# A change to a kernel

A Trainium2 kernel in Tile. Each change is traced through the code before it is run; then its result is given, and at the end why.

## The reference

~~~python
import jax, jax.numpy as jnp
from jax import lax
import numpy as np
D_MODEL = 4096
BATCH = 1
SEQ = 256
DEPTH = 1
N_BRANCHES = 2
POOL_WIDTH = D_MODEL // 2
CONV_WIDTH = D_MODEL // 2
POOL_WINDOWS = (2, 4, 8, 16)
N_POOL_GROUPS = len(POOL_WINDOWS)
POOL_GROUP_DIM = POOL_WIDTH // N_POOL_GROUPS
CONV_K = 3
NORM_EPS = 1e-6
SPLIT_SIZES = (POOL_WIDTH, POOL_WIDTH, CONV_WIDTH, CONV_WIDTH, CONV_WIDTH, CONV_WIDTH,
               N_BRANCHES * D_MODEL)
PROJ_WIDTH = sum(SPLIT_SIZES)
SPLIT_POINTS = tuple(int(v) for v in np.cumsum(SPLIT_SIZES)[:-1])
kernel_name = "hybrid_pool_shortconv_gated_merge"
def rmsnorm(x, w):
    xf = x.astype(jnp.float32)
    y = xf * lax.rsqrt(jnp.mean(xf * xf, axis=-1, keepdims=True) + NORM_EPS)
    return (y * w.astype(jnp.float32)).astype(x.dtype)
def causal_multiscale_pool(u, pool_w, pool_scale):
    b, s, _ = u.shape
    ug = u.reshape(b, s, N_POOL_GROUPS, POOL_GROUP_DIM).astype(jnp.float32)
    cs = lax.cumsum(ug, axis=1)
    cs_pad = jnp.concatenate([jnp.zeros((b, 1, N_POOL_GROUPS, POOL_GROUP_DIM), jnp.float32), cs], axis=1)
    t1 = jnp.arange(1, s + 1, dtype=jnp.float32)
    pooled = []
    for g, w in enumerate(POOL_WINDOWS):
        upper = cs_pad[:, 1:, g]
        lower = jnp.concatenate([jnp.zeros((b, w - 1, POOL_GROUP_DIM), jnp.float32),
                                 cs_pad[:, : s + 1 - w, g]], axis=1)
        count = jnp.minimum(t1, jnp.float32(w))[None, :, None]
        pooled.append((upper - lower) / count - ug[:, :, g])
    pooled = jnp.stack(pooled, axis=2).astype(u.dtype)
    mixed = jnp.einsum('bsgc,gcd->bsgd', pooled, pool_w)
    return mixed.reshape(b, s, POOL_WIDTH) * pool_scale
def causal_gated_shortconv(u, b_gate, c_gate, conv_w, conv_b):
    s = u.shape[1]
    v = c_gate * u
    vpad = jnp.pad(v, ((0, 0), (CONV_K - 1, 0), (0, 0)))
    y = conv_b + sum(conv_w[k] * vpad[:, k:k + s] for k in range(CONV_K))
    return b_gate * y
def setup_inputs(seed: int = 0) -> dict:
    key = jax.random.key(seed)
    ks = jax.random.split(key, 11)
    d = D_MODEL
    x = jax.random.normal(ks[0], (BATCH, SEQ, d), jnp.float32)
    norm_w = 1.0 + 0.02 * jax.random.normal(ks[1], (DEPTH, d), jnp.float32)
    w_in = jax.random.normal(ks[2], (DEPTH, d, PROJ_WIDTH), jnp.float32) * d ** -0.5
    pool_w = jax.random.normal(ks[3], (DEPTH, N_POOL_GROUPS, POOL_GROUP_DIM, POOL_GROUP_DIM), jnp.float32) * POOL_GROUP_DIM ** -0.5
    pool_scale = 1.0 + 0.1 * jax.random.normal(ks[4], (DEPTH, POOL_WIDTH), jnp.float32)
    conv_w = jax.random.normal(ks[5], (DEPTH, CONV_K, CONV_WIDTH), jnp.float32) * CONV_K ** -0.5
    conv_b = 0.02 * jax.random.normal(ks[6], (DEPTH, CONV_WIDTH), jnp.float32)
    gate_b = 0.02 * jax.random.normal(ks[7], (DEPTH, N_BRANCHES, d), jnp.float32)
    w_branch = jax.random.normal(ks[8], (DEPTH, N_BRANCHES, POOL_WIDTH, d), jnp.float32) * POOL_WIDTH ** -0.5
    w_out = jax.random.normal(ks[9], (DEPTH, d, d), jnp.float32) * d ** -0.5
    final_norm_w = 1.0 + 0.02 * jax.random.normal(ks[10], (d,), jnp.float32)
    return {"x": x, "norm_w": norm_w, "w_in": w_in, "pool_w": pool_w,
            "pool_scale": pool_scale, "conv_w": conv_w, "conv_b": conv_b,
            "gate_b": gate_b, "w_branch": w_branch, "w_out": w_out,
            "final_norm_w": final_norm_w}
def reference(x, norm_w, w_in, pool_w, pool_scale, conv_w, conv_b, gate_b, w_branch, w_out, final_norm_w):
    b, s, d = x.shape
    for l in range(DEPTH):
        h = rmsnorm(x, norm_w[l])
        proj = jnp.einsum('bsd,de->bse', h, w_in[l])
        u_p, z_p, u_c, b_c, c_c, z_c, g_logit = jnp.split(proj, SPLIT_POINTS, axis=-1)
        y_pool = causal_multiscale_pool(u_p, pool_w[l], pool_scale[l]) * jax.nn.silu(z_p)
        y_conv = causal_gated_shortconv(u_c, b_c, c_c, conv_w[l], conv_b[l]) * jax.nn.silu(z_c)
        ys = jnp.stack([y_pool, y_conv], axis=2)
        br = jnp.einsum('bsnc,ncd->bsnd', ys, w_branch[l])
        gates = jax.nn.sigmoid(g_logit.reshape(b, s, N_BRANCHES, d) + gate_b[l])
        merged = jnp.sum(gates * br, axis=2)
        x = x + jnp.einsum('bsd,de->bse', merged, w_out[l])
    return rmsnorm(x, final_norm_w)
_drawn_inputs = setup_inputs
def setup_inputs(seed=0):
    import zlib
    import numpy as np
    out = dict(_drawn_inputs(seed))
    spreads = {}
    factors = {'norm_w': 3.857, 'conv_b': 40.237, 'gate_b': 8.0, 'final_norm_w': 8.125, 'pool_scale': 8.0}
    for name, (base, spread) in spreads.items():
        noise = np.random.default_rng([zlib.crc32(name.encode()), seed]).standard_normal(out[name].shape)
        drawn = base * np.exp(spread * noise) if base else spread * noise
        out[name] = __import__('jax').numpy.asarray(drawn.astype(out[name].dtype))
    for name, factor in factors.items():
        out[name] = (out[name] * factor).astype(out[name].dtype)
    return out
~~~

## The kernel

This version passes the check below. Parts that the changes do not touch are left out, as marked.

~~~python
from collections import deque
from contextlib import ExitStack
import concourse.bass as bass
import concourse.tile as tile
from concourse import mybir
from concourse.masks import make_identity
from concourse._compat import with_exitstack
F32 = mybir.dt.float32
F32R = mybir.dt.float32r
BF16 = mybir.dt.bfloat16
AF = mybir.ActivationFunctionType
ALU = mybir.AluOpType
P = 128
T = 256
D = 4096
HALF = D // 2
NU = 1024
NH = 512
EPS = 1e-6
WINDOWS = (2, 4, 8, 16)
KB = 256
NP_X, NS_X = 10, 6
NP_Y, NS_Y = 6, 2
RING = 60
NRAW = 3
AHEAD = 3
TICK = 6
WARM = 10
TAIL = 3
@with_exitstack
def hybrid_block(ctx: ExitStack, tc: tile.TileContext, x, norm_w, w_in, pool_w, pool_scale,
# ... lines 32 to 36 left out
    def act(dst, src, func=AF.Copy, **kw):
        return pin(nc.scalar.activation(dst, src, func, **kw))
    def tt(dst, a, b, op):
        return pin(nc.vector.tensor_tensor(out=dst, in0=a, in1=b, op=op))
    def mul(dst, a, b):
        return tt(dst, a, b, ALU.mult)
    def add(dst, a, b):
        return tt(dst, a, b, ALU.add)
    def sub(dst, a, b):
        return tt(dst, a, b, ALU.subtract)
    def stt(dst, a, s, b, op0, op1, **kw):
        return pin(nc.vector.scalar_tensor_tensor(out=dst, in0=a, scalar=s, in1=b, op0=op0, op1=op1, **kw))
    def load(dst, src):
        return pin(nc.sync.dma_start(dst, src))
    def move(dst, src):
        return pin(nc.gpsimd.dma_start(dst, src))
    const = ctx.enter_context(tc.tile_pool(name="const", bufs=1))
    PSUM = bass.MemoryType.PSUM
    psum = ctx.enter_context(tc.tile_pool(name="psum", bufs=1, space=PSUM))
    dram = ctx.enter_context(tc.tile_pool(name="dram", bufs=1, space=bass.MemoryType.DRAM))
    def sb(name, shape, dt=F32):
        return const.tile(shape, dt, name=name)
# ... lines 59 to 61 left out
    R = sb("R", [P, 2, NU])
    E = sb("E", [P, 2, NU])
    Y = sb("Y", [P, 2, NU])
    V = sb("V", [P, 2, NH])
# ... lines 66 to 73 left out
    PE0 = psum.tile([P, 2, NH], F32, name="sums0")
    PE1 = [psum.tile([P, NH], F32, name=f"sums1{n}") for n in range(2)]
    PF = [psum.tile([P, NH], F32, name=f"shared{i}") for i in range(4)]
    gates_d = dram.tile([2, 4, P, 2, NU], F32, name="gates_d")
    y_d = dram.tile([2, 2, P, 4, 2, T], F32, name="y_d")
    m_d = dram.tile([4, P, 4, 2, T], F32, name="m_d")
    z_d = dram.tile([2, P, 2, NU], F32, name="z_d")
    o_d = dram.tile([3, P, 2, NU], F32, name="o_d")
    xrows = xf.rearrange("(t p) d -> p t d", p=P)
    xhome = (R, E, Y, R)
    def xs(a, b, t=None):
        q = xhome[a // NU]
        s = slice(a % NU, (b - 1) % NU + 1)
        return q[:, :, s] if t is None else q[:, t, s]
    def load_x(a, b, queue=None):
        pin((queue or nc.sync).dma_start(xs(a, b), xrows[:, :, a:b]))
    opening = ExitStack()
    ctx.enter_context(opening)
    op = opening.enter_context(tc.tile_pool(name="opening", bufs=1))
# ... lines 93 to 95 left out
    def p_slot(i):
        return arena[:, 4 * KB * i:4 * KB * (i + 1)].rearrange("p (a k t c) -> p a k t c", a=2, k=2, t=2)
    def s_slot(i):
        o = 4 * KB * NP_X + 7 * KB * i
        return arena[:, o:o + 7 * KB].rearrange("p (a o c) -> p a o c", a=2, o=7)
    def sp_slot(i):
        o = 4 * KB * NP_X + 7 * KB * i
        return arena[:, o:o + 4 * KB].rearrange("p (a k t c) -> p a k t c", a=2, k=2, t=2)
    Q3, Q5, Q6, Q7, A12, A22, A11, A21 = range(8)
    class Operand:
        def __init__(self, kind, view, region):
            self.kind, self.view, self.region = kind, view, region
            self.ready = False
    busy = {}
    class Ring:
        def __init__(self, size):
            self.size, self.head, self.live = size, 0, []
        def alloc(self, n):
            at = self.head if self.head + n <= self.size else 0
            for a, m, _ in self.live:
                if at < a + m and a < at + n:
                    return None
            if at == 0 and self.head + n > self.size and any(a >= self.head for a, _, _ in self.live):
                return None
            block = [at, n, False]
            self.live.append(block)
            self.head = at + n
            return block
        def release(self, block):
            block[2] = True
            while self.live and self.live[0][2]:
                self.live.pop(0)
    rg = Ring(RING)
    def piece(block, off, n):
        o = (block[0] + off) * KB
        return ring[:, o:o + n * KB]
    class Step:
        def __init__(self, unit, kind, src=None, op=None, **kw):
            self.unit, self.kind, self.src, self.op = unit, kind, src, op
            self.__dict__.update(kw)
            self.raw = None
            self.pre = []
        def micros(self):
            r = None if self.src is None else self.raw
            def both(block):
                self.h = piece(block, 0, 8).rearrange("p (k n) -> p k n", k=2)
                self.l = piece(block, 8, 8).rearrange("p (k n) -> p k n", k=2)
                self.block = block
                q = r.rearrange("p (k n) -> p k n", k=2)
                if self is steps[0]:
                    for k in range(2):
                        act(self.h[:, k], q[:, k])
                        sub(self.l[:, k], q[:, k], self.h[:, k].bitcast(F32))
                else:
                    act(self.h, q)
                    sub(self.l, q, self.h.bitcast(F32))
            if self.kind in "PN":
                return self.pre + [(16, None, both)]
            if self.kind == "S":
                q = r.rearrange("p (i n) -> p i n", i=4)
                tv = V
                def sums(_):
                    add(tv, q[:, 0:1].to_broadcast([P, 2, NH]), q[:, 1:3])
                def direct(block):
                    self.bd = block
                    self.dh = piece(block, 0, 6).rearrange("p (i n) -> p i n", i=3)
                    self.dl = piece(block, 6, 6).rearrange("p (i n) -> p i n", i=3)
                    act(self.dh, q[:, 1:4])
                    add(q[:, 0], tv[:, 0], q[:, 2])
                    sub(self.dl, q[:, 1:4], self.dh.bitcast(F32))
                    add(q[:, 1], q[:, 0], q[:, 3])
                def t13(block):
                    self.b13 = block
                    self.h13 = piece(block, 0, 4).rearrange("p (i n) -> p i n", i=2)
                    self.l13 = piece(block, 4, 4).rearrange("p (i n) -> p i n", i=2)
                    act(self.h13, tv)
                    sub(self.l13, tv, self.h13.bitcast(F32))
                def t24(block):
                    self.b24 = block
                    self.h24 = piece(block, 0, 4).rearrange("p (i n) -> p i n", i=2)
                    self.l24 = piece(block, 4, 4).rearrange("p (i n) -> p i n", i=2)
                    act(self.h24, q[:, 0:2])
                    sub(self.l24, q[:, 0:2], self.h24.bitcast(F32))
                return self.pre + [(0, None, sums), (12, None, direct), (8, None, t13), (8, None, t24)]
            if self.kind == "B":
                def parts(block):
                    self.block = block
                    self.h = piece(block, 0, 8).rearrange("p (t n) -> p t n", t=2)
                    self.l = piece(block, 8, 8).rearrange("p (t n) -> p t n", t=2)
                    act(self.h, R)
                    sub(self.l, R, self.h.bitcast(F32))
                return [(16, lambda: self.unit.flags.get("base"), parts)]
            if self.kind == "M":
                g = self.g
                e = E.rearrange("p a n -> p (a n)")[:, g * 1024:(g + 1) * 1024].rearrange(
                    "p (k t) -> p k t", k=4)
                def weights(block):
                    self.bw = block
                    self.h = piece(block, 0, 8).rearrange("p (k n) -> p k n", k=4)
                    self.l = piece(block, 8, 8).rearrange("p (k n) -> p k n", k=4)
                    q = r.rearrange("p (k n) -> p k n", k=4)
                    act(self.h, q)
                    sub(self.l, q, self.h.bitcast(F32))
                def pooled(block):
                    self.ba = block
                    self.ah = piece(block, 0, 4).rearrange("p (k t) -> p k t", k=4)
                    self.al = piece(block, 4, 4).rearrange("p (k t) -> p k t", k=4)
                    act(self.ah, e)
                    sub(self.al, e, self.ah.bitcast(F32))
                return [(16, None, weights), (8, lambda: self.unit.flags.get(f"pooled{g}"), pooled)]
        def groups(self):
            gs = []
            if self is steps[0]:
                for k in range(2):
                    for i in range(3):
                        for t in range(2):
                            for n in range(2):
                                cs = slice(n * NH, (n + 1) * NH)
                                ah, al = self.op.standing(k, t)
                                h, l = self.h[:, k, cs], self.l[:, k, cs]
                                gs.append([("E", t, n), [((ah, h), (al, h), (ah, l))[i]], None])
                gs[-1][2] = [self.block]
            elif self.kind in "PN":
                for t in self.toks:
                    for n in self.halves:
                        cs = slice(n * NH, (n + 1) * NH)
                        mm = {"E": [], "F": []}
                        for k in range(2):
                            ah, al = self.op.standing(k, t)
                            h, l = self.h[:, k, cs], self.l[:, k, cs]
                            mm["F" if self.kind == "N" and k == 0 else "E"] += [(ah, h), (ah, l), (al, h)]
                        gs += [[(b, t, n), mm[b], None] for b in "FE" if mm[b]]
                if self.final:
                    gs[-1][2] = [self.block]
            elif self.kind == "S":
                prods = {"M1": (A11, self.dh, self.dl, 0, ("F", 0, 0)),
                         "N3": (Q3, self.dh, self.dl, 1, ("E", 0, 0)),
                         "M2": (A12, self.dh, self.dl, 2, ("E", 0, 1)),
                         "N5": (Q5, self.h13, self.l13, 0, ("F", 0, 1)),
                         "N7": (Q7, self.h13, self.l13, 1, ("F", 1, 0)),
                         "N6": (Q6, self.h24, self.l24, 0, ("F", 1, 1)),
                         "N4": (A22, self.h24, self.l24, 1, ("E", 1, 1))}
                order = ("N3", "M2", "N4", "M1", "N5", "N7", "N6") if self.closing else (
                    "M1", "N3", "M2", "N5", "N7", "N6", "N4")
                v = self.op.view
                left = {id(self.bd): [self.bd, 3], id(self.b13): [self.b13, 2], id(self.b24): [self.b24, 2]}
                which = {"M1": self.bd, "N3": self.bd, "M2": self.bd, "N5": self.b13, "N7": self.b13,
                         "N6": self.b24, "N4": self.b24}
                for nm in order:
                    o, h, l, i, bank = prods[nm]
                    mm = [(v[:, 0, o], h[:, i]), (v[:, 0, o], l[:, i]), (v[:, 1, o], h[:, i])]
                    e = left[id(which[nm])]
                    e[1] -= 1
                    gs.append([bank, mm, [e[0]] if e[1] == 0 else None])
            return gs
    class Unit:
        def __init__(self, name, src, seq, ops, epi, scaled=False, before=None, dst=None):
            self.name, self.scaled, self.before, self.epi, self.dst = name, scaled, before, epi, dst or R
            self.flags = {}
            self.steps = []
            for kind, i in seq:
                if kind in "PSN":
                    self.steps.append(Step(self, kind, src(i).rearrange("(k p) n -> p k n", p=P), ops[i],
                                           toks=(0, 1), halves=(0, 1), final=True, closing=False))
                elif kind == "B":
                    self.steps.append(Step(self, "B", band=i))
                elif kind == "M":
                    self.steps.append(Step(self, "M", pw[i].rearrange("(k p) n -> p k n", p=P), g=i % 2))
            self.s = any(st.kind == "S" for st in self.steps)
            self.n = any(st.kind == "N" for st in self.steps)
            main = [st for st in self.steps if st.kind in "PSN"]
            if main[-1].kind == "S":
                main[-1].closing = True
            self.total, self.seen = {}, {}
            for st in main:
                if st.kind in "PN":
                    for t in range(2):
                        for n in range(2):
                            for k in "FE":
                                b = (k, t, n)
                                more = (6 if k == "E" else 0) if st.kind == "P" else 3
                                self.total[b] = self.total.get(b, 0) + more
                else:
                    for b in (("F", 0, 0), ("E", 0, 0), ("E", 0, 1), ("F", 0, 1), ("F", 1, 0), ("F", 1, 1),
                              ("E", 1, 1)):
                        self.total[b] = self.total.get(b, 0) + 3
        def closed(self, *banks):
            return all(self.seen.get(b, 0) == self.total.get(b, 0) for b in banks)
    SHARED = [("F", t, n) for t in range(2) for n in range(2)]
    def bank_of(b):
        kind, t, n = b
        return PF[2 * t + n] if kind == "F" else PE1[n] if t else PE0[:, n]
    def shared(i):
        return PF[i]
    def evacuate(u, t):
        dst = E if u.s or u.n else u.dst
        kw = dict(scale=rin[:, t:t + 1]) if u.scaled else {}
        if t == 0:
            act(dst[:, t], PE0.rearrange("p n c -> p (n c)"), **kw)
        else:
            for n in range(2):
                act(dst[:, t, n * NH:(n + 1) * NH], PE1[n], **kw)
    def join(u):
        u.flags["joined"] = True
        def q(t, n):
            return u.dst[:, t, n * NH:(n + 1) * NH]
        act(q(0, 1), shared(0))
        add(q(1, 0), q(0, 1), shared(3))
        add(q(1, 1), q(1, 0), shared(2))
        sub(q(0, 0), shared(1), q(1, 0))
        sub(q(1, 0), q(0, 0), shared(2))
    def combine(u):
# ... lines 308 to 316 left out
        u.flags["base"] = True
    def transposes(src, done):
        items = []
        for j in range(4):
            def f(j=j):
                for i in range(2):
                    for t in range(2):
                        c = (2 * j + i) * P
                        pin(nc.tensor.transpose(shared(j)[:, i * T + t * P:i * T + (t + 1) * P],
                                                src[:, t, c:c + P], ident))
                done(j)
            items.append(f)
        return items
    def pairs(items):
        return [lambda a=a, b=b: (a(), b()) for a, b in zip(items[::2], items[1::2])]
    def put(dst, src):
        for k in range(2):
            move(dst[:, :, 1 - k], src.rearrange("p (q k) t -> p q k t", k=2)[:, :, k])
    def chan(tile_):
        return tile_.rearrange("p a n -> p (a n)").rearrange("p (b t) -> p b t", t=T)
    def bankview(j):
        return shared(j).rearrange("p (b t) -> p b t", t=T)
    def gap(n):
        return [None] * n
    def sigmoid_mul():
        return gap(4) + [lambda: act(E, R, AF.Sigmoid)] + gap(1) + [lambda: mul(R, R, E)]
    units = []
    def make_ops(np_, ns_, p_regions, s_regions):
        ops = []
        for i in range(np_):
            r = p_regions[i]
            v = p_slot(r[1]) if r[0] == "p" else sp_slot(r[1])
            ops.append(Operand("P", v, r))
        for i in range(ns_):
            ops.append(Operand("S", s_slot(s_regions[i][1]), s_regions[i]))
        return ops
    def standing_p(o):
        return lambda k, t: (o.view[:, 0, 1 - k, t], o.view[:, 1, 1 - k, t])
# ... lines 355 to 362 left out
        o.standing = standing_p(o)
    def sequence(np_, ns_):
        ps, ss = list(range(np_)), list(range(np_, np_ + ns_))
        seq = [("P", ps.pop(0)) for _ in range(np_ - max(ns_ - 1, 0) if ns_ else np_)]
        while ss:
            seq.append(("S", ss.pop(0)))
            if ps:
                seq.append(("P", ps.pop(0)))
        return seq
    def spread_sequence(np_, ns_):
        ps, ss = list(range(np_)), list(range(np_, np_ + ns_))
        n = np_ + ns_
        at = {2 + (n - 3) * i // ns_ for i in range(ns_)}
        return [("S", ss.pop(0)) if i in at else ("P", ps.pop(0)) for i in range(n)]
# ... lines 377 to 380 left out
    def in_unit(name, col, epi, seq=None, **kw):
        def src(i):
            return win[2 * i * P:(2 * i + 2) * P, col:col + NU]
        units.append(Unit(name, src, seq or seq_x, x_ops, epi, scaled=True, **kw))
        return units[-1]
    def conv_units(c, first=False):
        base = 2 * HALF + c * NU
        def c_epi(u):
# ... lines 389 to 404 left out
        def gate(j):
            y = chan(Y)[:, 2 * j:2 * j + 2]
            mul(y, bankview(j), y)
        def z_epi(u):
            return sigmoid_mul() + [lambda: move(z_d[c], R)]
        def b_epi(u):
            return [lambda: move(E, z_d[c])] + gap(6) + [lambda: mul(R, R, E)] + gap(4) + transposes(R, gate) + [
                lambda: put(y_d[1, c], chan(Y))]
        in_unit(f"cu{c}", base, lambda u: [], seq=seq_0 if first else None, dst=Y)
        in_unit(f"cc{c}", base + 2 * HALF, c_epi)
        in_unit(f"cz{c}", base + 3 * HALF, z_epi)
        in_unit(f"cb{c}", base + HALF, b_epi)
    def pool_units(c):
        def z_epi(u):
            return sigmoid_mul() + [
                lambda: move(E[:, 0], pool_scale[0, None, c * NU:(c + 1) * NU].to_broadcast([P, NU]))
            ] + gap(5) + [lambda: mul(Y, R, E[:, 0:1].to_broadcast([P, 2, NU]))]
        in_unit(f"pz{c}", HALF + c * NU, z_epi)
        in_unit(f"pu{c}", c * NU, lambda u: [])
        return units[-1]
    def make_bands(c):
        if c == 0:
            pool = bands_open.enter_context(tc.tile_pool(name="bands", bufs=1))
            band_pool.update(cnt=pool.tile([P, 2], F32, name="cnt"),
                             bands=pool.tile([P, 2, T], F32R, name="bands"),
                             edge=pool.tile([P, 2, P], F32R, name="edge"),
                             ic=pool.tile([P, 16], F32, name="ic"))
# ... lines 432 to 452 left out
            pin(nc.vector.tensor_copy(bands[:, g, P:T], fb[:, P:T]))
    def band_sums(st):
        c = st.band
        for b in range(8):
            g = b // 4
            o = shared(b // 2)[:, (b % 2) * T:(b % 2 + 1) * T]
            cs = slice(b * P, (b + 1) * P)
            bands, edge = band_pool["bands"], band_pool["edge"]
            pin(nc.tensor.matmul(o, st.h[:, 0, cs], bands[:, g], start=True, stop=False))
            pin(nc.tensor.matmul(o, st.l[:, 0, cs], bands[:, g], start=False, stop=False))
            pin(nc.tensor.matmul(o[:, P:T], st.h[:, 1, cs], edge[:, g], start=False, stop=False))
            pin(nc.tensor.matmul(o[:, P:T], st.l[:, 1, cs], edge[:, g], start=False, stop=True))
        rg.release(st.block)
        e = chan(E)
        for i in range(2):
            w = WINDOWS[2 * c + i]
            for j in (2 * i, 2 * i + 1):
                act(e[:, 2 * j:2 * j + 2], bankview(j), scale=1.0 / w)
                mul(e[:, 2 * j:2 * j + 2, 0:w - 1], bankview(j)[:, :, 0:w - 1],
                    band_pool["ic"][:, None, 0:w - 1].to_broadcast([P, 2, w - 1]))
            st.unit.flags[f"pooled{i}"] = True
    def mix(st):
        g = st.g
        for t in range(2):
            o = shared(2 * g + t)
            ts = slice(t * P, (t + 1) * P)
            for k in range(4):
                for i, (a, b) in enumerate(((st.ah, st.h), (st.ah, st.l), (st.al, st.h))):
                    pin(nc.tensor.matmul(o, a[:, k, ts], b[:, k], start=(k, i) == (0, 0), stop=(k, i) == (3, 2)))
        rg.release(st.bw)
        rg.release(st.ba)
        cs = slice(g * NH, (g + 1) * NH)
        for t in range(2):
            mul(R[:, t, cs], shared(2 * g + t), Y[:, t, cs])
        if g == 1:
            c = st.c
            def copy(j):
                act(chan(E)[:, 2 * j:2 * j + 2], bankview(j))
            queue.extend(gap(3) + transposes(R, copy) + [lambda: put(y_d[0, c], chan(E))])
    def gate_unit(n, c, before=None):
        def start():
            if before:
                before()
            move(Y[:, 0], gate_b[0, n, None, c * NU:(c + 1) * NU].to_broadcast([P, NU]))
        def epi(u):
            return gap(2) + [lambda: add(R, R, Y[:, 0:1].to_broadcast([P, 2, NU]))] + gap(3) + [
                lambda: act(R, R, AF.Sigmoid), lambda: move(gates_d[n, c], R)]
        return in_unit(f"g{n}_{c}", 6 * HALF + n * D + c * NU, epi,
                       seq=seq_even if (n, c) != (0, 0) else None, before=start)
    def branch_unit(n, c):
        def epi(u):
            if n == 0:
                return gap(2) + [lambda: mul(Y, R, Y)]
            items = [lambda: move(E, gates_d[n, c])] + gap(7)
            def copy(j):
                act(chan(Y)[:, 2 * j:2 * j + 2], bankview(j))
            return items + [lambda: mul(R, R, E), None, lambda: add(R, R, Y)] + gap(5) + pairs(
                transposes(R, copy)) + [
                lambda: c < 3 and put(m_d[c], chan(Y)), lambda: merged.update({c: now[0] + (STORED if c < 3 else 0)})]
        def src(i):
            return wbr[n][2 * i * P:(2 * i + 2) * P, c * NU:(c + 1) * NU]
        units.append(Unit(f"b{n}_{c}", src, seq_y, y_ops[n], epi,
                          before=None if n else lambda: move(Y, gates_d[n, c])))
        return units[-1]
    merged = {}
    def out_unit(c):
        cs = slice(c * NU, (c + 1) * NU)
        def start():
            move(Y[:, 0], final_norm_w[None, cs].to_broadcast([P, NU]))
        def epi(u):
            def square():
                for t in range(2):
                    act(E[:, t], R[:, t], AF.Square, accum_out=ossq[:, t, c:c + 1])
            return [lambda: move(E, xrows[:, :, cs])] + gap(10) + [lambda: add(R, R, E)] + gap(3) + [
                square, lambda: mul(R, R, Y[:, 0:1].to_broadcast([P, 2, NU])), lambda: move(o_d[c], R)]
        def src(i):
            return wout[2 * i * P:(2 * i + 2) * P, cs]
        seq = seq_even if c else seq_x
        if c == 3:
            ps, ss = list(range(NP_X)), list(range(NP_X, NP_X + NS_X))
            at = {1 + (len(ps) + NS_X - TAIL - 2) * i // (NS_X - 1) for i in range(NS_X)}
            seq = [("S", ss.pop(0)) if i in at else ("P", ps.pop(0)) for i in range(NP_X + NS_X)]
        units.append(Unit(f"o{c}", src, seq, m_ops, epi, before=start))
        return units[-1]
    def fill_p(o, src):
        act(o.view[:, 0], src)
        sub(o.view[:, 1], src, o.view[:, 0].bitcast(F32))
        o.ready = True
    def sums_s(st):
        sub(st[:, Q5], st[:, A21], st[:, A22])
        sub(st[:, Q6], st[:, Q5], st[:, A11])
        sub(st[:, Q7], st[:, A11], st[:, A21])
        add(st[:, Q3], st[:, A12], st[:, Q6])
    def fill_s(o, st):
        sums_s(st)
        act(o.view[:, 0], st[:, 0:7])
        sub(o.view[:, 1], st[:, 0:7], o.view[:, 0].bitcast(F32))
        o.ready = True
# ... lines 551 to 571 left out
        def __init__(self, o, src, free, ready):
            self.o, self.free, self.ready, self.src = o, free, ready, src
            self.at = self.st = None
        def fetch(self, st):
            self.at, self.st = now[0], st
            move(st[:, 4:8].rearrange("p o c -> p (o c)"), self.src)
        def fill(self):
            if self.o.kind == "P":
                fill_p(self.o, self.st[:, 4:8].rearrange("p (k t) c -> p k t c", k=2))
            else:
                fill_s(self.o, self.st)
    class Direct:
        def __init__(self, o, src, free, ready):
            self.o, self.free, self.ready, self.src = o, free, ready, src
            self.at, self.st = None, None
        def fill(self):
            fill_direct(self.o, self.src)
    fills = deque()
    now = [0]
    LANDING, STORED = 6, 7
    def pop_fill(force=False):
        now[0] += 1
        if fills and fills[0].free():
            f = fills[0]
            if isinstance(f, Direct):
                if f.ready():
                    fills.popleft().fill()
                    return
                assert not force
            elif f.at is not None and (force or now[0] >= f.at + LANDING):
                fills.popleft().fill()
                return
        used = [f.st for f in fills if f.at is not None]
        nxt = next((f for f in fills if f.at is None), None)
        if nxt is None or isinstance(nxt, Direct) or not nxt.ready():
            return
        st = next((q for q in stages if not any(q is u for u in used)), None)
        if st is not None:
            nxt.fetch(st)
    def later(o, src, free, ready):
        fills.append(Fill(o, src, free, ready))
    conv_units(0, first=True)
    conv_units(1)
    with_band = []
    for c in range(2):
        with_band.append(pool_units(c))
    for n_, c_ in [(n_, c_) for c_ in range(4) for n_ in range(2)]:
        gate_unit(n_, c_)
    last_x = units[-1]
    for c in range(4):
        branch_unit(0, c)
        branch_unit(1, c)
    last_y = units[-2], units[-1]
    for c in range(4):
        out_unit(c)
    def insert(u, c, owner):
        main = u.steps
        b = Step(owner, "B", band=c)
        ms = [Step(owner, "M", pw[2 * c + g].rearrange("(k p) n -> p k n", p=P), g=g, c=c) for g in range(2)]
# ... lines 631 to 634 left out
        while ssteps:
            seq.append(ssteps.pop(0))
            if rest:
                seq.append(rest.pop(0))
        seq += rest
        for s in main:
            s.closing = False
        if seq[-1].kind == "S":
            seq[-1].closing = True
        u.steps = seq
    for c in range(2):
        i = units.index(with_band[c])
        insert(units[i + 1], c, units[i])
    steps = [s for u in units for s in u.steps]
    for u in units:
        for s in u.steps:
            s.host = u
    last = units[-1]
    assert all(s.kind == "P" for s in last.steps[-TAIL:])
    tail = last.steps[-TAIL:]
    def uses(o):
        return sum(1 for s in steps if s.op is o)
    for o in x_ops + y_ops[0] + y_ops[1] + m_ops:
        o.left = uses(o)
    def freed(prev):
        return lambda: prev is None or prev.left == 0
    by_region = {o.region: o for o in x_ops}
    rows = op.tile([P, P], F32, name="rows")
    ones = op.tile([P, P], F32, name="ones")
    rbc = op.tile([P, T], F32, name="rbc")
    std = op.tile([P, P], F32, name="std")
    extra = ring[:, (RING - NS_X) * KB:].rearrange("p (j a c) -> p j a c", j=NS_X, a=2) if NS_X else None
    rg.size = RING - NS_X
    warm = op.tile([P, 2 * P], BF16, name="warm")
    pin(nc.vector.memset(warm, 0.0))
    make_identity(nc, ident)
    pin(nc.gpsimd.memset(ones, 1.0))
    def warm_up(n):
        for _ in range(n):
            pin(nc.tensor.matmul(shared(3)[:, 0:2 * P], warm[:, 0:P], warm, start=True, stop=True))
    warm_up(WARM)
    rows_n = op.tile([32, P], F32, name="rows_n")
# ... lines 677 to 679 left out
    def params():
        pin(nc.tensor.transpose(shared(2)[:, 0:32], rows_n, ident[0:32, 0:32]))
        act(par_n, shared(2)[:, 0:32])
    def conv_params():
        pin(nc.tensor.transpose(shared(3)[:, 0:64], rows[0:64, :], ident[0:64, 0:64]))
        act(par, shared(3)[:, 0:64])
# ... lines 686 to 696 left out
    def square(c):
        for t in range(2):
            sl = xs(c * NH, (c + 1) * NH, t)
            junk = sa[:, 4 * t:4 * t + 4].rearrange("p o c -> p (o c)")
            if t == 0:
                act(junk, sl, AF.Square, accum_out=ssq[:, t, c:c + 1])
            else:
                stt(junk, sl, 1.0, sl, ALU.mult, ALU.mult, accum_out=ssq[:, t, c:c + 1])
    def diagonals():
        for t, q in enumerate((rows, std)):
            pin(nc.vector.tensor_scalar(out=q, in0=ident, scalar1=rin[:, t:t + 1], scalar2=None, op0=ALU.mult))
    def spread():
        for t, q in enumerate((rows, std)):
            pin(nc.tensor.matmul(shared(2)[:, t * P:(t + 1) * P], ones, q, start=True, stop=True))
    def spread_out():
        pin(nc.vector.tensor_copy(rbc, shared(2)[:, 0:T]))
        pin(nc.vector.reciprocal(out=std, in_=rbc[:, 0:P]))
    def turn(p):
        b = shared(p % 2 + (2 if p >= NP_X else 0))
        for k in range(2):
            for t in range(2):
                a = (2 * p + k) * P
                pin(nc.tensor.transpose(b[:, k * T + t * P:k * T + (t + 1) * P], xs(a, a + P, t), ident))
        return b.rearrange("p (k t) -> p k t", k=2)
    def col(p, k):
        return par_n[:, 2 * p + k:2 * p + k + 1]
    def x_direct(p):
        o = x_ops[p]
        b = turn(p)
        for k in range(2):
            act(o.view[:, 0, 1 - k], b[:, k].rearrange("p (t c) -> p t c", t=2), scale=col(p, k))
        for k in range(2):
            stt(o.view[:, 1, 1 - k], b[:, k].rearrange("p (t c) -> p t c", t=2), col(p, k),
                o.view[:, 0, 1 - k].bitcast(F32), ALU.mult, ALU.subtract)
        o.ready = True
    def x_stage(j):
        p = NP_X + j
        b = turn(p)
        for k in range(2):
            act(xs(2 * p * P, 2 * (p + 1) * P, k), b[:, k], scale=col(p, k))
    early = (sa, V.rearrange("p i n -> p (i n)").rearrange("p (o c) -> p o c", o=8))
    def x_sums(j):
        p = NP_X + j
        st = early[j % 2]
        a = xs(2 * p * P, 2 * (p + 1) * P)
        for k in range(2):
            o = A11 if k == 0 else A12
            mul(st[:, o:o + 2].rearrange("p t c -> p (t c)"), a[:, k], rbc)
        sums_s(st)
        mul(st[:, Q3], st[:, Q3], std)
    def x_fill(j):
        p = NP_X + j
        o, st = x_ops[p], early[j % 2]
        act(st[:, A12:A12 + 2].rearrange("p t c -> p (t c)"), xs(2 * p * P, 2 * (p + 1) * P)[:, 1])
        act(o.view[:, 0], st[:, 0:7])
        act(extra[:, j, 0], st[:, A21])
        sub(o.view[:, 1], st[:, 0:7], o.view[:, 0].bitcast(F32))
        sub(extra[:, j, 1], st[:, A21], extra[:, j, 0].bitcast(F32))
        o.ready = True
    for j in range(NS_X):
        o = x_ops[NP_X + j]
        o.standing = lambda k, t, o=o, j=j: (
            (extra[:, j, 0], extra[:, j, 1]) if (k, t) == (0, 1) else
            tuple(o.view[:, a, {(0, 0): A11, (1, 0): A12, (1, 1): A22}[k, t]] for a in range(2)))
    def before(i, fn, *args):
        steps[i].pre.append((0, None, lambda _: fn(*args)))
    def norm():
        rstd_of(ssq, rin, "rin")
    squares = {2: (0,), 3: (1,), 4: (5, 4), 5: (2,), 6: (6, 3), 7: (7,)}
    staged = {9: 5, 10: 5, 11: 6, 12: 7, 13: 8, 14: 8, 15: 9}
    for i in range(len(units[0].steps) + 2):
        if i < NP_X:
            before(i, x_direct, i)
        for c in squares.get(i, ()):
            before(i, square, c)
        if i == 4:
# ... lines 773 to 786 left out
        if 10 <= i < 10 + NS_X:
            before(i, x_sums, i - 10)
    loaded = [s for s in steps if s.src is not None]
    for i, s in enumerate(loaded):
        s.load_index = i
    state = dict(limit=0, nl=0, np=0, micros=None, prepared=0, now=0, mm=0)
    queue = deque()
    def issue_load(s):
        i = s.load_index
        r = raw[:, i % NRAW]
        if s.kind == "M":
            load(r.rearrange("p (k n) -> p k n", k=4), s.src)
        elif i == 0:
            for k in range(2):
                load(r.rearrange("p (k n) -> p k n", k=2)[:, k], s.src[:, k])
        else:
            load(r.rearrange("p (k n) -> p k n", k=2), s.src)
        s.raw = r
    def pump():
        while True:
            moved = False
            nl = state["nl"]
            if nl < len(loaded) and (nl < NRAW or loaded[nl - NRAW].prepared):
                issue_load(loaded[nl])
                state["nl"] += 1
                if nl < 3:
                    for a, b in (((T, NH),), ((NH, NU),), ((NU, 2 * NU), (2 * NU, 3 * NU)))[nl]:
                        load_x(a, b)
                moved = True
            i = state["np"]
            if i < len(steps) and i <= state["limit"]:
                s = steps[i]
                if s.src is None or s.raw is not None:
                    if state["micros"] is None:
                        state["micros"] = deque(s.micros())
                    if state["micros"]:
                        size, guard, fn = state["micros"][0]
                        if guard is None or guard():
                            block = rg.alloc(size) if size else True
                            if block is not None:
                                state["micros"].popleft()
                                fn(block)
                                moved = True
                    if not state["micros"]:
                        s.prepared = True
                        state["micros"] = None
                        state["np"] += 1
                        moved = True
            if not moved:
                return
    for s in steps:
        s.prepared = False
    def tick():
        if queue:
            f = queue.popleft()
            if f:
                f()
        pop_fill()
    def multiply(u, st, group):
        b, mm, release = group
        ps = bank_of(b)
        for lhs, rhs in mm:
            n = u.seen.get(b, 0)
            pin(nc.tensor.matmul(ps, lhs, rhs, start=n == 0, stop=n == u.total[b] - 1))
            u.seen[b] = n + 1
        for block in release or ():
            rg.release(block)
        state["mm"] += len(mm)
    def after_group(u, b):
        if b[0] == "E" and u is not last:
            t = b[1]
            if u.closed(("E", t, 0), ("E", t, 1)) and not u.flags.get(f"e{t}"):
                u.flags[f"e{t}"] = True
                evacuate(u, t)
        while state["mm"] >= TICK:
            state["mm"] -= TICK
            tick()
        state["limit"] = state["now"] + min(AHEAD, state["now"] + 1)
        pump()
# ... lines 866 to 876 left out
    def order_of(seq):
        return [i for _, i in seq]
    def queue_fills():
        for n in range(2):
            for i in order_of(seq_y):
                o = y_ops[n][i]
                later(o, y_d[n, i // 4][:, i % 4].rearrange("p k t -> p (k t)"), freed(o.prev), lambda: True)
        for i in order_of(seq_x):
            o = m_ops[i]
            c = i // 4
            if c < 3:
                later(o, m_d[c][:, i % 4].rearrange("p k t -> p (k t)"), freed(o.prev), lambda c=c: c in merged and now[0] >= merged[c])
            else:
                src = chan(Y)[:, 2 * (i % 4):2 * (i % 4) + 2].rearrange("p k (t c) -> p k t c", t=2)
                fills.append(Direct(o, src, freed(o.prev), lambda: 3 in merged))
    def run_step(u, st):
        if st.kind == "B":
            band_sums(st)
            state["mm"] += 10
            after_group(u, ("F", 0, 0))
            return
        if st.kind == "M":
            mix(st)
            state["mm"] += 24
            after_group(u, ("F", 0, 0))
            return
        while not st.op.ready:
            pop_fill(True)
        gs = st.groups()
        for i, g in enumerate(gs):
            multiply(u, st, g)
            if i == len(gs) - 1:
                st.op.left -= 1
            after_group(u, g[0])
    for u in units:
# ... lines 912 to 917 left out
        if u is last_x:
            bands_open.close()
            more = ctx.enter_context(tc.tile_pool(name="more", bufs=1))
            stages.append(more.tile([P, 8, P], F32, name="sb"))
# ... lines 922 to 924 left out
        for st in u.steps:
# ... lines 926 to 944 left out
    def unpark(c):
        i = last_raw + c
        parked[c] = raw[:, i % NRAW].rearrange("p (t n) -> p t n", t=2)
        load(parked[c], o_d[c])
    lead = last.steps[:-TAIL]
    combined = False
    for st in lead:
# ... lines 952 to 975 left out
    def finish_half(t, n):
        cs = slice(n * NH, (n + 1) * NH)
        add(R[:, t, cs], bank_of(("E", t, n)), R[:, t, cs])
        act(V[:, n], R[:, t, cs], AF.Square, accum_out=ossq[:, t, 3 + n:4 + n])
        mul(E[:, t, cs], R[:, t, cs], Y[:, 0, cs])
# ... lines 981 to 1004 left out
_INS = ["x", "norm_w", "w_in", "pool_w", "pool_scale", "conv_w", "conv_b", "gate_b", "w_branch",
        "w_out", "final_norm_w"]
_OUTS = [((1, 256, 4096), "float32")]
def kernel(**inputs):
# ... lines 1009 to 1015 left out
    for name in _INS:
        a = _np.ascontiguousarray(inputs[name])
        arrays[f"in_{name}_dram"] = a
        args.append(nc.dram_tensor(f"in_{name}_dram", a.shape, _mybir.dt.from_np(a.dtype), kind="ExternalInput").ap())
    for i, (shape, dtype) in enumerate(_OUTS):
        dt = _mybir.dt.from_np(_np.dtype(dtype))
        args.append(nc.dram_tensor(f"out_{i}_dram", shape, dt, kind="ExternalOutput").ap())
# ... lines 1023 to 1027 left out
~~~

## The check

Each version is built for the chip and then run in the instruction-level simulator with its race detector on. The run must end, and the outputs must be finite and agree with the reference within bounds. A version can fail by a data race, a semaphore race, a deadlock, NaN or inf, wrong values, a read of memory that it has not written, or a refusal by the build. The simulator fills memory that was never written with NaN and refuses most reads of bytes that still belong to an earlier tile. Tile gives a tile its slot at its first write; tiles of one tag take their slots in the order in which the code first writes them, while other ready work may be reordered; a deadlock over slots is found when the kernel is built.

## Change 1, to the kernel above

~~~diff
--- before.py
+++ after.py
@@ -112,18 +112,24 @@
             self.size, self.head, self.live = size, 0, []
         def alloc(self, n):
             at = self.head if self.head + n <= self.size else 0
-            for a, m, _ in self.live:
+            for a, m, _, _ in self.live:
                 if at < a + m and a < at + n:
                     return None
-            if at == 0 and self.head + n > self.size and any(a >= self.head for a, _, _ in self.live):
+            if at == 0 and self.head + n > self.size and any(a >= self.head for a, *_ in self.live):
                 return None
-            block = [at, n, False]
+            block = [at, n, 0, n]
             self.live.append(block)
             self.head = at + n
             return block
-        def release(self, block):
-            block[2] = True
+        def release(self, block, n):
+            block[2] += n
             while self.live and self.live[0][2]:
+                first = self.live[0]
+                first[0] += first[2]
+                first[1] -= first[2]
+                first[2] = 0
+                if first[1]:
+                    break
                 self.live.pop(0)
     rg = Ring(RING)
     def piece(block, off, n):
@@ -134,23 +140,22 @@
             self.unit, self.kind, self.src, self.op = unit, kind, src, op
             self.__dict__.update(kw)
             self.raw = None
+            self.ending = False
             self.pre = []
         def micros(self):
             r = None if self.src is None else self.raw
-            def both(block):
-                self.h = piece(block, 0, 8).rearrange("p (k n) -> p k n", k=2)
-                self.l = piece(block, 8, 8).rearrange("p (k n) -> p k n", k=2)
-                self.block = block
-                q = r.rearrange("p (k n) -> p k n", k=2)
-                if self is steps[0]:
-                    for k in range(2):
-                        act(self.h[:, k], q[:, k])
-                        sub(self.l[:, k], q[:, k], self.h[:, k].bitcast(F32))
-                else:
-                    act(self.h, q)
-                    sub(self.l, q, self.h.bitcast(F32))
+            def half(n):
+                def f(block):
+                    self.blocks[n] = block
+                    self.h[n] = piece(block, 0, 4).rearrange("p (k n) -> p k n", k=2)
+                    self.l[n] = piece(block, 4, 4).rearrange("p (k n) -> p k n", k=2)
+                    q = r.rearrange("p (k n) -> p k n", k=2)[:, :, n * NH:(n + 1) * NH]
+                    act(self.h[n], q)
+                    sub(self.l[n], q, self.h[n].bitcast(F32))
+                return f
             if self.kind in "PN":
-                return self.pre + [(16, None, both)]
+                self.blocks, self.h, self.l = [None] * 2, [None] * 2, [None] * 2
+                return self.pre + [(8, None, half(0)), (8, None, half(1))]
             if self.kind == "S":
                 q = r.rearrange("p (i n) -> p i n", i=4)
                 tv = V
@@ -158,22 +163,22 @@
                     add(tv, q[:, 0:1].to_broadcast([P, 2, NH]), q[:, 1:3])
                 def direct(block):
                     self.bd = block
-                    self.dh = piece(block, 0, 6).rearrange("p (i n) -> p i n", i=3)
-                    self.dl = piece(block, 6, 6).rearrange("p (i n) -> p i n", i=3)
+                    d = piece(block, 0, 12).rearrange("p (i a n) -> p i a n", i=3, a=2)
+                    self.dh, self.dl = d[:, :, 0], d[:, :, 1]
                     act(self.dh, q[:, 1:4])
                     add(q[:, 0], tv[:, 0], q[:, 2])
                     sub(self.dl, q[:, 1:4], self.dh.bitcast(F32))
                     add(q[:, 1], q[:, 0], q[:, 3])
                 def t13(block):
                     self.b13 = block
-                    self.h13 = piece(block, 0, 4).rearrange("p (i n) -> p i n", i=2)
-                    self.l13 = piece(block, 4, 4).rearrange("p (i n) -> p i n", i=2)
+                    t = piece(block, 0, 8).rearrange("p (i a n) -> p i a n", i=2, a=2)
+                    self.h13, self.l13 = t[:, :, 0], t[:, :, 1]
                     act(self.h13, tv)
                     sub(self.l13, tv, self.h13.bitcast(F32))
                 def t24(block):
                     self.b24 = block
-                    self.h24 = piece(block, 0, 4).rearrange("p (i n) -> p i n", i=2)
-                    self.l24 = piece(block, 4, 4).rearrange("p (i n) -> p i n", i=2)
+                    t = piece(block, 0, 8).rearrange("p (i a n) -> p i a n", i=2, a=2)
+                    self.h24, self.l24 = t[:, :, 0], t[:, :, 1]
                     act(self.h24, q[:, 0:2])
                     sub(self.l24, q[:, 0:2], self.h24.bitcast(F32))
                 return self.pre + [(0, None, sums), (12, None, direct), (8, None, t13), (8, None, t24)]
@@ -206,27 +211,27 @@
         def groups(self):
             gs = []
             if self is steps[0]:
-                for k in range(2):
+                for n in range(2):
                     for i in range(3):
                         for t in range(2):
-                            for n in range(2):
-                                cs = slice(n * NH, (n + 1) * NH)
+                            for k in range(2):
                                 ah, al = self.op.standing(k, t)
-                                h, l = self.h[:, k, cs], self.l[:, k, cs]
+                                h, l = self.h[n][:, k], self.l[n][:, k]
                                 gs.append([("E", t, n), [((ah, h), (al, h), (ah, l))[i]], None])
-                gs[-1][2] = [self.block]
+                    gs[-1][2] = [(self.blocks[n], 8)]
             elif self.kind in "PN":
-                for t in self.toks:
-                    for n in self.halves:
-                        cs = slice(n * NH, (n + 1) * NH)
-                        mm = {"E": [], "F": []}
-                        for k in range(2):
-                            ah, al = self.op.standing(k, t)
-                            h, l = self.h[:, k, cs], self.l[:, k, cs]
-                            mm["F" if self.kind == "N" and k == 0 else "E"] += [(ah, h), (ah, l), (al, h)]
-                        gs += [[(b, t, n), mm[b], None] for b in "FE" if mm[b]]
-                if self.final:
-                    gs[-1][2] = [self.block]
+                order = [(t, n) for n in self.halves for t in self.toks]
+                if self.ending:
+                    order = [(t, n) for t in self.toks for n in self.halves]
+                for t, n in order:
+                    mm = {"E": [], "F": []}
+                    for k in range(2):
+                        ah, al = self.op.standing(k, t)
+                        h, l = self.h[n][:, k], self.l[n][:, k]
+                        mm["F" if self.kind == "N" and k == 0 else "E"] += [(ah, h), (ah, l), (al, h)]
+                    gs += [[(b, t, n), mm[b], None] for b in "FE" if mm[b]]
+                    if self.final and t == self.toks[-1]:
+                        gs[-1][2] = [(self.blocks[n], 8)]
             elif self.kind == "S":
                 prods = {"M1": (A11, self.dh, self.dl, 0, ("F", 0, 0)),
                          "N3": (Q3, self.dh, self.dl, 1, ("E", 0, 0)),
@@ -238,15 +243,15 @@
                 order = ("N3", "M2", "N4", "M1", "N5", "N7", "N6") if self.closing else (
                     "M1", "N3", "M2", "N5", "N7", "N6", "N4")
                 v = self.op.view
-                left = {id(self.bd): [self.bd, 3], id(self.b13): [self.b13, 2], id(self.b24): [self.b24, 2]}
-                which = {"M1": self.bd, "N3": self.bd, "M2": self.bd, "N5": self.b13, "N7": self.b13,
-                         "N6": self.b24, "N4": self.b24}
+                left = {}
                 for nm in order:
                     o, h, l, i, bank = prods[nm]
                     mm = [(v[:, 0, o], h[:, i]), (v[:, 0, o], l[:, i]), (v[:, 1, o], h[:, i])]
-                    e = left[id(which[nm])]
-                    e[1] -= 1
-                    gs.append([bank, mm, [e[0]] if e[1] == 0 else None])
+                    block = {"M": self.bd, "N": self.bd}[nm[0]] if nm in ("M1", "N3", "M2") else (
+                        self.b13 if nm in ("N5", "N7") else self.b24)
+                    left[id(block)] = left.get(id(block), 0) + 4
+                    done = left[id(block)] == block[3]
+                    gs.append([bank, mm, [(block, block[3] if self.closing else 4)] if done or not self.closing else None])
             return gs
     class Unit:
         def __init__(self, name, src, seq, ops, epi, scaled=False, before=None, dst=None):
@@ -462,7 +467,7 @@
             pin(nc.tensor.matmul(o, st.l[:, 0, cs], bands[:, g], start=False, stop=False))
             pin(nc.tensor.matmul(o[:, P:T], st.h[:, 1, cs], edge[:, g], start=False, stop=False))
             pin(nc.tensor.matmul(o[:, P:T], st.l[:, 1, cs], edge[:, g], start=False, stop=True))
-        rg.release(st.block)
+        rg.release(st.block, 16)
         e = chan(E)
         for i in range(2):
             w = WINDOWS[2 * c + i]
@@ -479,8 +484,8 @@
             for k in range(4):
                 for i, (a, b) in enumerate(((st.ah, st.h), (st.ah, st.l), (st.al, st.h))):
                     pin(nc.tensor.matmul(o, a[:, k, ts], b[:, k], start=(k, i) == (0, 0), stop=(k, i) == (3, 2)))
-        rg.release(st.bw)
-        rg.release(st.ba)
+        rg.release(st.bw, 16)
+        rg.release(st.ba, 8)
         cs = slice(g * NH, (g + 1) * NH)
         for t in range(2):
             mul(R[:, t, cs], shared(2 * g + t), Y[:, t, cs])
@@ -652,6 +657,8 @@
     last = units[-1]
     assert all(s.kind == "P" for s in last.steps[-TAIL:])
     tail = last.steps[-TAIL:]
+    for u in units:
+        u.steps[-1].ending = True
     def uses(o):
         return sum(1 for s in steps if s.op is o)
     for o in x_ops + y_ops[0] + y_ops[1] + m_ops:
@@ -797,8 +804,9 @@
         if s.kind == "M":
             load(r.rearrange("p (k n) -> p k n", k=4), s.src)
         elif i == 0:
-            for k in range(2):
-                load(r.rearrange("p (k n) -> p k n", k=2)[:, k], s.src[:, k])
+            for n in range(2):
+                cs = slice(n * NH, (n + 1) * NH)
+                load(r.rearrange("p (k n) -> p k n", k=2)[:, :, cs], s.src[:, :, cs])
         else:
             load(r.rearrange("p (k n) -> p k n", k=2), s.src)
         s.raw = r
@@ -849,8 +857,8 @@
             n = u.seen.get(b, 0)
             pin(nc.tensor.matmul(ps, lhs, rhs, start=n == 0, stop=n == u.total[b] - 1))
             u.seen[b] = n + 1
-        for block in release or ():
-            rg.release(block)
+        for block, n in release or ():
+            rg.release(block, n)
         state["mm"] += len(mm)
     def after_group(u, b):
         if b[0] == "E" and u is not last:
~~~

### Trace

1. Hunks in the diff's order.
 - `Ring.alloc`/`release`: blocks become `[at, n, released, total]`, and the front block is trimmed from its start.
 - `Step.__init__`: adds `ending`.
 - `half(n)`: kinds P and N get two blocks of 8 pieces instead of one of 16.
 - `direct`, `t13`, `t24`: high and low parts are interleaved per product.
 - `groups`: order for `steps[0]`, order for P/N, partial releases for S.
 - `band_sums`, `mix`: `release` gets counts 16, 16 and 8.
 - `ending` is set on each unit's last step.
 - `issue_load`: load 0 is split by column half.
 - `multiply`: unpacks `(block, n)`.
 No pool, tag or PSUM tile changes, and every semaphore still comes from the builder.

2. Ring arithmetic. Does `block[2] += n` with a trim free bytes still needed? Take the S block `[0, 12, 0, 12]`. Release 4 gives `first[0]=4, first[1]=8, first[2]=0`, then break. Two more give 8/4, then 12/0, and it is popped. If the block is not at the front, `[2]` accumulates. When the block in front is popped, the `while` sees a nonzero `[2]` and trims by the sum. A fresh block has `[2]` = 0 and stops the loop. A trimmed block is a suffix of itself, so the freed part is always a prefix. The remaining condition is that consumption goes in prefix order (step 4).

3. Does trimming confuse the wrap test `any(a >= self.head ...)`? Without a wrap, each live block has a + m <= head with m > 0, so a < head before and after a trim. After a wrap, older blocks have a >= head, and trimming only raises a. Full case: head 16 and an old block at 16 gives overlap at `at < a + m and a < at + n`, hence None. Both unpackings match four fields. `piece` uses `block[0]`, which now moves, but every printed call to `piece` is in a micro run by `fn(block)` right after `alloc`. Later users hold views. Closed.

4. S layout. `piece(block, 0, 12)` is 12*256 = 3072 columns = 3*2*512. `d[:, :, 0]` and `d[:, :, 1]` are [P, 3, 512] views. Product i owns pieces 4i to 4i+3, high then low.
 - Non-closing order M1 (i=0), N3 (1), M2 (2); N5 (0), N7 (1); N6 (0), N4 (1). Each group releases 4, in ascending i, after its three matmuls are emitted. Prefix order holds in all three blocks.
 - Closing order N3, M2, N4, M1, N5, N7, N6 is not prefix order. There `left` counts 4, 8, 12 against `block[3]` = 12, and 4, 8 against 8; only the last group releases, with `block[3]`. For b24, N4 gives 4 and N6 gives 8, released at N6.
 The pump after M1 may write pieces 0 to 3, while N3 and M2 read 4 to 11. Write-after-read against M1's matmul is on the same tile bytes in program order, which the builder tracks. Closed by `h[:, i]`, `l[:, i]` naming only product i.

5. P/N halves. `piece(block, 0, 4)` is 1024 columns = 2*512, matching `q[:, :, n*NH:(n+1)*NH]` of [P, 2, 512]. Readers use `self.h[n][:, k]`, [P, 512]. Middle P step: order (0,0),(1,0),(0,1),(1,1) as (t,n). With `t == toks[-1]` = 1, block 0 is released after (1,0) and block 1 after (1,1). Ending step: (0,0),(0,1),(1,0),(1,1), so block 0 goes after (1,0) and block 1 after (1,1). Neither is freed before its last reader. For N, `gs[-1]` is the E group, emitted after F; both precede the release.

6. First step. n, i, t, k loops give 2*3*2*2 = 24 single-matmul groups. Each of the four E banks gets 6, as `total` adds for a P step. `start=n == 0` in `multiply` uses the counter, so the first toucher of each bank has it whatever the order. One bank is 512 fp32, and each (t, n) has its own, so no start clears another sum's bits: the Trainium skill's page on PSUM gives the zero region as the 2 KiB bank. `gs[-1][2]` is inside the n loop, so groups 12 and 24 release blocks 0 and 1.

7. Split load 0. The two halves write columns [0,512) and [512,1024) of both k rows, from `s.src[:, :, cs]` of equal shape. Together they cover all 2048 columns, and each `half(n)` reads bytes that one of them wrote. The last dimension stays contiguous.

8. Can allocation stall for ever? Slots come in step order and a running step's predecessors have released everything. S needs 28 of 54, M 24, P 16; halves of 8 wrap more easily than 16. M's `pooled` guard waits on `band_sums`, which belongs to an earlier step. The final `TAIL` of 3 P steps may hold 48 pieces together in a ring of 54 or 60 (where the size is restored is not printed). At 60, floor((60-h)/8) + floor(h/8) is at least 6, since the remainders total at most 14 and 46 pieces or more remain. At 54 with heads of multiples of 4, h=12 gives 5+1 and h=20 gives 4+2: 6 blocks again. The tail's setting of `toks`, `halves`, `final` is left out. If `final` holds only for the last quarter, block 0 of a tail step stays live, but no later step allocates.

9. Earlier release lets preparation run further ahead, up to `now + AHEAD`. Can it clobber a shared PSUM bank? In unit 0, N steps accumulate in F banks while `turn` writes `shared`. `x_direct(i)` for i < 10 runs as a pre of step i, and preparation is in order. The placement of `x_stage` is partly left out; `staged` lists values 5 to 9. If N begins at step 10, it runs only once prepared, so pres of steps up to 9 precede it. That argument does not depend on how ring space is cut.

10. V and the raw slots. `sums` writes V, and `direct` and `t13` read it; the micros may straddle ticks if space is short. Whether `taps` or `c_epi` writes V is left out. `t24` reads `q[:, 0:2]`, which `direct` wrote in order. A raw slot is reused only after `prepared`, set when both halves are emitted. `unpark` timing is left out; finer releases do not by themselves hold back the tail's preparation.

11. Evacuation. `closed` counts per bank. The last P step keeps the token-major order by `ending`. In S-closing units M2 closes E(0,·) and N4 closes E(1,·). A changed order inside middle steps cannot close a bank early, since totals are unchanged. N's last F bank is still (1,1). R, E and Y uses go by flags and ticks: 24 matmuls per P step as before, with no new clobber in the printed lines.

12. Release callers: `band_sums` frees 16 of 16, `mix` frees 16 of 16 and 8 of 8, and `multiply` unpacks pairs. `st.block` is still set in `parts` for kind B, the only printed reader. All operands are SBUF slices with the same dtypes, and the interleaved views have three dimensions.

13. Weighing. No fault was found. The riskiest access is a new activation writing pieces just freed inside a live S block, closed by the ascending product order and by whole-block release when `closing`. Residual doubt lies in the unprinted tail and V users. The forecast is a pass.

Verdict before the run: it passes the check (chance of passing: 88 in 100).

### Result

The version passed the check. It also gave the right result on a Trainium2 chip.

## Why change 1 passed

A near version gave wrong values:

~~~text
output 0 (1, 256, 4096): relative error 6.072e-01 (under 2e-2 is asked for); farthest at (0, 11, 204): -21.830780029296875 for 8.126226425170898
~~~

From that version to this one:

~~~diff
--- before.py
+++ after.py
@@ -244,4 +244,5 @@
                     "M1", "N3", "M2", "N5", "N7", "N6", "N4")
                 v = self.op.view
+                left = {}
                 for nm in order:
                     o, h, l, i, bank = prods[nm]
@@ -249,5 +250,7 @@
                     block = {"M": self.bd, "N": self.bd}[nm[0]] if nm in ("M1", "N3", "M2") else (
                         self.b13 if nm in ("N5", "N7") else self.b24)
-                    gs.append([bank, mm, [(block, 4)]])
+                    left[id(block)] = left.get(id(block), 0) + 4
+                    done = left[id(block)] == block[3]
+                    gs.append([bank, mm, [(block, block[3] if self.closing else 4)] if done or not self.closing else None])
             return gs
     class Unit:
~~~

The weakest place is the closing order in `groups`. `release` can only trim the front of a block: `first[0] += first[2]`. A partial release is therefore sound only while products are consumed in layout order.

The order `"M1", "N3", "M2", "N5", "N7", "N6", "N4"` does this. The closing order `("N3", "M2", "N4", "M1", "N5", "N7", "N6")` does not: N3 is index 1 of `bd`, and N4 is index 1 of `b24`.

The passing version holds everything back there with `block[3] if self.closing else 4` and `done or not self.closing`. Counts of 4, 8, 12 or 4, 8 free the block only after its last product.

The near version released `(block, 4)` after every group. After N3 it freed pieces 0 to 3 of `bd`, which M1 still needed; N4's count on `b24` waited behind `bd` and `b13` and, once N7 had emptied `b13`, freed pieces 0 to 3 of `b24`, which N6 still needed. `pump` in `after_group` could then put a later step's parts there before M1's or N6's matmuls were emitted. Those matmuls would read ordered, finite, wrong operands, which fits relative error 6.072e-01 with no race or NaN. The message names no product, so which block was overwritten is likely, not shown. The rule comes from the code: a block frees by prefix.

The trace in hindsight. The forecast was right. Step 4 decided it: it set both product orders against the prefix layout and found that the closing order "is not prefix order", saved only by the release of `block[3]`. That is exactly what the near version lacked. Recounted: 3072 columns, 24 single-matmul groups, 6 per bank, and 28, 24 and 16 pieces hold. 

Steps 8, 9 and 10 leaned on left-out lines: the tail's `final`, the ring's restored size, the placing of `x_stage`, and users of V. Step 9's "If N begins at step 10" was a guess, since `seq_0` is not printed. The pass and the correct chip result settle these doubts for this version.

To carry over. When a whole-block release becomes a partial one that frees from the front, compare every consumption order, including a special order for the closing step, with the layout of the block. Where they differ, each front part of the block must be held until the last reader of that part has been emitted.
